# A change to a kernel

A Trainium2 kernel in Tile. Each change is traced through the code before it is run; then its result is given, and at the end why.

## The inputs

From the reference program:

~~~python
D_MODEL = 2048
BATCH = 1
SEQ = 256
DEPTH = 1
N_META = 16
HEAD_DIM = 64
ATTN_WIDTH = D_MODEL // 2
N_HEADS = ATTN_WIDTH // HEAD_DIM
N_KV_HEADS = N_HEADS // 4
KV_GROUP = N_HEADS // N_KV_HEADS
KV_WIDTH = N_KV_HEADS * HEAD_DIM
SSM_WIDTH = D_MODEL - ATTN_WIDTH
SSM_GROUP_CH = 16
SSM_GROUPS = SSM_WIDTH // SSM_GROUP_CH
SSM_STATE = 64
WINDOW = 128
BLOCK = 128
PAD = BLOCK - N_META
D_FF = 4 * D_MODEL
IN_WIDTH = ATTN_WIDTH + 2 * KV_WIDTH + SSM_WIDTH
NORM_EPS = 1e-6
NEG_INF = -1e30
STEP_MIN = 1e-3
STEP_MAX = 1e-1
_first_inputs = first_inputs
_narrow_inputs = first_inputs
GRID_W = 64
CTX_LEN = 256
BRANCH_WIDTH = 1024
N_BRANCH = 3
HY_WIDTH = BRANCH_WIDTH
HY_ORDER = 2
HY_CONV = 3
HY_EMB = 33
HY_BANDS = (HY_EMB - 1) // 2
HY_FILTER_HIDDEN = 64
HY_DECAY_TARGET = 1e-2
HY_FAST_DECAY = 0.3
HY_SLOW_DECAY = 1.5
HG_HEADS = 8
HG_DK = 128
HG_DV = BRANCH_WIDTH // HG_HEADS
HG_FWIDTH = HG_HEADS * HG_DK
HG_WIDTH = HG_HEADS * HG_DV
HG_F_MIN = 1e-30
DN_QK_HEADS = 4
def setup_inputs(seed=0):
    out = dict(first_inputs(seed))
    for name, value in second_inputs(seed + 1).items():
        if name != "x":
            out[name + "_2"] = value
    return out
def setup_inputs(seed=0):
    import zlib
    import numpy as np
    out = dict(_drawn_inputs(seed))
    spreads = {}
    factors = {'ssm_lambda_re': 200.0,
     'c_ctx_2': 2.767,
     'ssm_lambda_im': 28.672,
     'ssm_log_step': 29.92,
     'ssm_b_re': 38.952,
     'ssm_b_im': 39.184,
     'ssm_c_re': 39.288,
     'ssm_c_im': 38.672}
    for name, (base, spread) in spreads.items():
        noise = np.random.default_rng([zlib.crc32(name.encode()), seed]).standard_normal(out[name].shape)
        drawn = base * np.exp(spread * noise) if base else spread * noise
        out[name] = __import__('jax').numpy.asarray(drawn.astype(out[name].dtype))
    for name, factor in factors.items():
        out[name] = (out[name] * factor).astype(out[name].dtype)
    return out
~~~

## The kernel

This version passes the check below. Parts that the changes do not touch are left out, as marked.

~~~python
import math
from contextlib import ExitStack, contextmanager
import numpy as np
import concourse.bass as bass
import concourse.tile as tile
from concourse import mybir
F32 = mybir.dt.float32
F32R = mybir.dt.float32r
I32 = mybir.dt.int32
AF = mybir.ActivationFunctionType
ALU = mybir.AluOpType
AX = mybir.AxisListType
PSUM = bass.MemoryType.PSUM
D = 2048
NT = 256
L1 = 272
RATES = (0.2, 0.3, 0.5, 0.5)
RATE_C = 0.26
MAGIC = 12582912.0
TWO_PI_IN = 6.283185
# ... lines 21 to 27 left out
class Vecs:
    def __init__(self):
        self.parts, self.at, self.n = [], {}, 0
    def add(self, name, a):
        a = np.asarray(a, np.float32)
        if a.shape[0] < 128:
            a = np.concatenate([a, np.zeros((128 - a.shape[0], a.shape[1]), np.float32)], 0)
        self.at[name] = (self.n, self.n + a.shape[1])
        self.parts.append(a)
        self.n += a.shape[1]
def layout(inp):
# ... lines 39 to 41 left out
    rep = lambda row: np.broadcast_to(row.reshape(1, -1), (128, row.size))
# ... lines 43 to 62 left out
    vec.add("sinks", rep(f["attn_sinks"][0]))
    st = lambda a: a.reshape(32, 128).T
    vec.add("lre", st(f["ssm_lambda_re"][0]))
    vec.add("lim", st(f["ssm_lambda_im"][0]))
    vec.add("lst", st(np.repeat(f["ssm_log_step"][0][:, None], 64, 1)))
    bc = {}
    for nm in ("re", "im"):
        b = f["ssm_b_" + nm][0].reshape(32, 2, 64, 16)
        bb = np.zeros((2, 64, 32, 2, 16), np.float32)
        c = f["ssm_c_" + nm][0].reshape(32, 2, 16, 64)
        cc = np.zeros((2, 64, 32, 2, 16), np.float32)
# ... lines 74 to 76 left out
        bc[nm] = (bb.reshape(128, 8, 128), cc.reshape(128, 8, 128))
    out["ssm_bc"] = np.stack([bc["re"][0], bc["im"][0], bc["re"][1], bc["im"][1]], 2).transpose(1, 0, 2, 3)
    w2 = f["w_in_2"][0]
    for nm_, lo, hi in (("ff", 0, 1024), ("fb", 1024, 2048), ("dk", 3072, 3584), ("dv", 3584, 4608),
                        ("hq", 4640, 5664), ("hg", 5664, 6688), ("dq", 6688, 7200), ("dz", 7200, 8224),
                        ("hy", 8224, 11296)):
        out["w2_" + nm_] = pack(w2[:, lo:hi], 8, 256)
# ... lines 84 to 93 left out
    cc = np.zeros((128, 16, 32), np.float32)
# ... lines 95 to 100 left out
    out["hy_w3"] = np.concatenate([f["hy_filt_w3_2"][0], np.zeros((64, 4096), np.float32)], 0)
    fw = np.zeros((128, 128), np.float32)
# ... lines 103 to 109 left out
    for j in range(3):
        vec.add(f"hcw{j}", cols(f["hy_conv_w_2"][0][j]))
    vec.add("hcb", cols(f["hy_conv_b_2"][0]))
    for nm_ in "qkv":
        for j in range(3):
            vec.add(f"dc{nm_}{j}", cols(f[f"dn_conv_{nm_}_2"][0][j]))
    vec.add("hgw", f["hg_norm_w_2"][0][:, None])
    vec.add("dnw", f["dn_norm_w_2"][0][:, None])
    vec.add("alog", np.concatenate([f["dn_a_log_2"][0].reshape(16), np.zeros(16, np.float32)])[:, None])
    vec.add("dtb", np.concatenate([f["dn_dt_bias_2"][0].reshape(16), np.zeros(16, np.float32)])[:, None])
    vec.add("lbl", np.concatenate([cols(f["hg_lb_logits_2"][d, 0]) for d in range(2)], 1))
    out["vecs"] = np.concatenate(vec.parts, 1)
# ... lines 122 to 138 stand in the diff
    i_ = np.arange(128)
    up = (i_[:, None] <= i_[None, :]).astype(np.float32)
    late.add("triu", up)
    late.add("tril", up.T)
    late.add("triu1", up - np.eye(128))
    late.add("tril1", up.T - np.eye(128))
    bm = np.zeros((128, 4, 32))
    for b in range(4):
        bm[32 * b:32 * b + 32, b] = 1
    late.add("blockmask", bm.reshape(128, 128))
    s_, t_ = np.arange(32)[:, None], np.arange(32)[None, :]
    lev = [((s_ // (2 * h)) == (t_ // (2 * h))) & ((s_ // h) % 2 == 0) & ((t_ // h) % 2 == 1) for h in (16, 8, 4, 2, 1)]
    for nm_, tr in (("mcf", False), ("mcb", True)):
        m = np.stack([(l.T if tr else l) for l in lev] + [s_ == t_], 1).astype(np.float32)
        late.add(nm_, np.tile(m.reshape(32, 192), (4, 1)))
    seg = np.zeros((2, 128, 7, 128), np.float32)
    j_ = i_[:, None]
    for li, h in enumerate((64, 32, 16, 8, 4, 2, 1)):
# ... lines 157 to 162 left out
    m_, ff_ = np.arange(128)[:, None], np.arange(128)[None, :]
    ang = [2 * np.pi * ((2 * m_ + e) * (2 * ff_ + 1) % 1024) / 1024 for e in range(2)]
    fwd = [g(a) for a in ang for g in (np.cos, np.sin)]
    out["dft"] = np.stack(fwd + [a.T * (2.0 / 512) for a in fwd], 1)
    L = 256
    t1 = np.linspace(0.0, 1.0, L, dtype=np.float32)[:, None]
    a1 = np.float32(2.0 * math.pi / L) * np.arange(L, dtype=np.float32)[:, None]
    bands = np.linspace(1e-4, 15, 16, dtype=np.float32)[None, :]
    feats = np.concatenate([t1, np.cos(bands * a1), -np.sin(bands * a1)], -1)
    late.add("feats", feats.T)
    deltas = np.abs(np.linspace(math.log(1e-2) / 1.5, math.log(1e-2) / 0.3, 1024, dtype=np.float32))
    out["window"] = np.exp(-t1 * deltas[None, :]).reshape(128, 2, 1024)
    out["cst"] = np.concatenate(cst.parts, 1)
    out["late"] = np.concatenate(late.parts, 1)
    out = {k: np.ascontiguousarray(v, dtype=np.float32) for k, v in out.items()}
    return out, vec.at, (cst.at, late.at)
def emit(tc, I, out, vat, cat):
    nc = tc.nc
    ctx = ExitStack()
    V, A, T = nc.vector, nc.scalar, nc.tensor
    def pool(name, bufs, **kw):
        return ctx.enter_context(tc.tile_pool(name=name, bufs=bufs, **kw))
# ... lines 185 to 204 left out
    def behind(*ins):
        with ExitStack() as es:
            for i in ins:
                es.enter_context(tc.issue_after(i.ins))
            yield
    def dma(out_, in_):
        with band(-1):
            nc.sync.dma_start(out_, in_)
    cst_p = pool("cst", 1)
# ... lines 214 to 220 left out
    tp_p = pool("tp", 2, space=PSUM)
    ps1 = ExitStack()
    sm_p = ps1.enter_context(tc.tile_pool(name="sm1", bufs=1, space=PSUM))
    def tl(p, shape, tag, dt=F32):
        return p.tile(list(shape), dt, name=uid(tag), tag=tag)
    def psum(tag, shape):
        p = {"a": acc_p, "tp": tp_p, "sm": sm_p, "v": sm_p}[tag]
        return p.tile(list(shape), F32, name=uid("ps"), tag=tag)
    cst = tl(cst_p, [128, I["cst"].shape[1]], "cst")
    vec = tl(cst_p, [128, I["vecs"].shape[1]], "vec")
    p2 = ExitStack()
# ... lines 232 to 238 stand in the diff
    nx = tl(s1_p, [128, 2, D], "nx")
    meta = tl(s1_p, [16, D], "meta")
    dma(meta, I["meta"])
    for t in range(2):
        dma(nx[:, t], I["x"][t * 128:(t + 1) * 128])
    dma(cst, I["cst"])
    dma(vec, I["vecs"])
    late = [None]
    def C(name, a=0, b=None):
        src, at = (cst, cat[0]) if name in cat[0] else (late[0], cat[1])
        s, e = at[name]
        return src[:, s + a:(e if b is None else s + b)]
# ... lines 251 to 253 left out
    ident = C("ident")
    ones = C("ones")
    cvals = {}
    def cval(v):
        if v not in cvals:
            t = tl(cst_p, [128, 1], uid("cv"))
            V.memset(t, v)
            cvals[v] = t
        return cvals[v]
# ... lines 263 to 266 left out
    def drain():
        if side[0] is not None:
            for _ in side[0]:
# ... lines 270 to 273 left out
    class Pacer:
        def __init__(self, k, per):
            self.k, self.per, self.left = k, per, per
        def __call__(self, cost):
# ... lines 278 to 280 left out
            return tc.issue_after(subs[min(self.k, len(subs) - 1)].ins)
    def load_w(ap):
        for i in range(2):
            with band(0):
# ... lines 285 to 289 left out
                pace[1] = V.tensor_tensor(out=l, in0=w, in1=h.bitcast(F32), op=ALU.subtract)
                subs.append(pace[1])
# ... lines 292 to 298 left out
    def linear(xh, xl, W, ci, evict, toks=((0, 128), (128, 256)), kb0=0, nkb=None, mid=None):
# ... lines 300 to 302 left out
        def products(t, kb, i, h, l):
            lo, hi = toks[t]
            for j in range(2):
                k = kb * 4 + i * 2 + j
                hs, ls = h[:, j * 512:(j + 1) * 512], l[:, j * 512:(j + 1) * 512]
                mm = T.matmul(acc[t], xh[k][:, lo:hi], hs, start=(k == 0), stop=False)
                if t == 0 and j == 0:
                    prods.append(mm)
                T.matmul(acc[t], xh[k][:, lo:hi], ls, start=False, stop=False)
                T.matmul(acc[t], xl[k][:, lo:hi], hs, start=False, stop=(k == nk - 1))
        for kb in range(nkb):
            held = []
            for i, h, l in load_w(W[ci, kb0 + kb]):
# ... lines 316 to 318 left out
                else:
                    products(0, kb, i, h, l)
                    held.append((i, h, l))
# ... lines 322 to 331 left out
    def linear_t(xh, xl, W, ci, n, evict, mid=None):
# ... lines 333 to 335 left out
        for kb in range(nkb):
            for i, h, l in load_w(W[ci, kb]):
                for c in range(2):
                    for j in range(4):
                        k = kb * 8 + i * 4 + j
                        s = slice(j * 256 + c * 128, j * 256 + (c + 1) * 128)
                        mm = T.matmul(acc[c], h[:, s], xh[k][:, 0:n], start=(k == 0), stop=False)
                        if c == 0 and j == 0:
                            prods.append(mm)
# ... lines 345 to 351 left out
    def split(src, hi, lo, scale=None):
        if scale is None:
            A.activation(out=hi, in_=src, func=AF.Copy)
            V.tensor_tensor(out=lo, in0=src, in1=hi.bitcast(F32), op=ALU.subtract)
        else:
            A.activation(out=hi, in_=src, func=AF.Copy, scale=scale)
            V.scalar_tensor_tensor(out=lo, in0=src, scalar=scale, in1=hi.bitcast(F32),
                                   op0=ALU.mult, op1=ALU.subtract)
# ... lines 360 to 362 left out
    def rstd_of(ss, n, eps, p=128):
        A.activation(out=ss, in_=ss, func=AF.Sqrt, scale=1.0 / n, bias=cval(eps)[:p])
        V.reciprocal(out=ss, in_=ss)
    def norm_tokens(src, dst, ss, junk, p=128):
        A.activation(out=junk[:p], in_=src, func=AF.Square, accum_out=ss)
        rstd_of(ss, D, 1e-6, p)
        V.tensor_scalar(out=dst, in0=src, scalar1=ss, scalar2=None, op0=ALU.mult)
    def transpose_in(src, hi, lo, gcol, k, tag="a"):
        n = sum(p for _, p in src)
        ps = psum(tag, [128, n])
        o = 0
        for ap, p in src:
            T.transpose(ps[:, o:o + p], ap[:, k * 128:(k + 1) * 128], ident[:p, :p])
# ... lines 376 to 378 left out
    def ada_steps(p, row, dst, j0, n):
# ... lines 380 to 382 left out
        for at, (i, j) in enumerate(steps):
            own = wa_p[0] is not None
            if j == 0:
# ... lines 386 to 388 left out
                with ExitStack() as es:
                    if i and own:
                        es.enter_context(tc.issue_after(pace[0].ins))
                    nc.sync.dma_start(cb, I["cvec"][row, i * 1024:(i + 1) * 1024].partition_broadcast(128))
# ... lines 393 to 396 left out
            while at + len(ahead) < min(at + 1 + own, len(steps)):
                i_, j_ = steps[at + len(ahead)]
                w = tl(wa_p[0], [128, 1024], "wa") if own else tl(wr_p, [128, 1024], "w")
                with ExitStack() as es:
                    if own:
                        es.enter_context(tc.issue_after(pace[0].ins))
                    nc.sync.dma_start(w, I["w_ada"][j0 - 32 + j_][:, i_ * 1024:(i_ + 1) * 1024])
                ahead.append(w)
            w = ahead.pop(0)
            with ExitStack() as es:
                if own:
                    es.enter_context(tc.issue_after(pace[1].ins))
# ... lines 409 to 412 left out
        V.tensor_tensor(out=o, in0=part[:, :, 0], in1=part[:, :, 1], op=ALU.add)
        V.tensor_tensor(out=o, in0=o, in1=VC("b_ada", j0, j0 + n), op=ALU.add)
        if j0 <= 64 < j0 + n:
            V.tensor_scalar(out=dst[:, 64:80], in0=dst[:, 64:80], scalar1=1.0, scalar2=None, op0=ALU.add)
    def ada_both(p, dsts):
        cT = tl(p, [128, 16, 32], "cT")
        nc.sync.dma_start(cT.rearrange("p k c -> p (k c)"), I["ccol"])
        A.activation(out=cT, in_=cT, func=AF.Silu)
        for s in range(4):
            ps = psum("tp", [128, 256])
            for k in range(16):
                w = tl(wr_p, [128, 1024], "w")
                nc.sync.dma_start(w, I["w_ada0"][s, k])
# ... lines 426 to 432 left out
            for b in range(2):
                T.transpose(pt[:, b], ev[:, b * 128:(b + 1) * 128], ident)
            pair = lambda a: a.rearrange("p (g b) -> p g b", b=2)
            for r, dst in enumerate(dsts):
# ... lines 437 to 441 left out
    def modulate_in(src, dst, sc, sh, k, ks=None):
        ks = k if ks is None else ks
        ps = psum("a", [128, NT])
        for t in range(2):
            T.transpose(ps[:, t * 128:(t + 1) * 128], src[t][:, ks * 128:(ks + 1) * 128], ident)
        m = tl(stg_p, [128, 512], "stg")
        if k % 2:
            A.activation(out=m[:, :NT], in_=ps, func=AF.Identity, scale=sc, bias=sh)
        else:
            V.tensor_scalar(out=m[:, :NT], in0=ps, scalar1=sc, scalar2=sh, op0=ALU.mult, op1=ALU.add)
        split(m[:, :NT], dst[0][k][:, :NT], dst[1][k][:, :NT])
    junk = tl(s1_p, [128, D], "junk")
    ss = tl(s1_p, [128, 3], "ss")
    norm_tokens(meta, meta, ss[:16, 2:3], junk, 16)
    for t in range(2):
        norm_tokens(nx[:, t], nx[:, t], ss[:, t:t + 1], junk)
    hT = xT_tiles("A", 16, L1)
    for k in range(16):
# ... lines 460 to 466 stand in the diff
    def ts(o, i, s1, op0, s2=None, op1=None):
        if op1 is None:
            V.tensor_scalar(out=o, in0=i, scalar1=s1, scalar2=None, op0=op0)
        else:
            V.tensor_scalar(out=o, in0=i, scalar1=s1, scalar2=s2, op0=op0, op1=op1)
    def tt(o, a, b, op):
        V.tensor_tensor(out=o, in0=a, in1=b, op=op)
    def stt(o, a, s, b, op0, op1):
        V.scalar_tensor_tensor(out=o, in0=a, scalar=s, in1=b, op0=op0, op1=op1)
    def poly(o, xx, coef):
        ts(o, xx, coef[-1], ALU.mult, coef[-2], ALU.add)
        for cf in coef[-3::-1]:
            tt(o, o, xx, ALU.mult)
            ts(o, o, cf, ALU.add)
    def exp_parts(a, nm_):
        n, r, p, q, tmp = (st(f"{nm_}{s}") for s in "nrpqt")
        ac = st(nm_ + "c")
        ts(ac, a, -127.0 * math.log(2.0), ALU.max, 127.4 * math.log(2.0), ALU.min)
        ts(n, ac, 1.0 / math.log(2.0), ALU.mult, MAGIC, ALU.add)
        ts(n, n, MAGIC, ALU.subtract)
        stt(r, n, -0.693359375, ac, ALU.mult, ALU.add)
        stt(r, n, 2.12194440e-4, r, ALU.mult, ALU.add)
        poly(q, r, [1.0] + [1.0 / math.factorial(i) for i in range(2, 9)])
        tt(q, q, r, ALU.mult)
        ni = tl(sp_p, [128, NS], nm_ + "i", I32)
        ts(ni, n, 127.0, ALU.add)
        ts(ni, ni, 23, ALU.logical_shift_left)
        V.tensor_copy(p, ni.bitcast(F32))
        return p, q
    def mexp(a, nm_):
        p, q = exp_parts(a, nm_)
        e = st(nm_ + "e")
        stt(e, q, 1.0, p, ALU.add, ALU.mult)
        m = st(nm_ + "m")
        tt(m, q, p, ALU.mult)
        ts(p, p, 1.0, ALU.subtract)
# ... lines 503 to 505 left out
    delta, _ = mexp(VC("lst"), "es")
    are, th = st("are"), st("th")
    tt(are, lre, delta, ALU.mult)
    tt(th, lim, delta, ALU.mult)
    rdec, em1 = mexp(are, "er")
    n1, b1 = st("n1"), st("b1")
    ts(n1, th, 1.0 / (2 * math.pi), ALU.mult, MAGIC, ALU.add)
    ts(n1, n1, MAGIC, ALU.subtract)
# ... lines 514 to 516 left out
    stt(b1, n1, -c1, th, ALU.mult, ALU.add)
    stt(b1, n1, -c2, b1, ALU.mult, ALU.add)
    stt(b1, n1, -c3, b1, ALU.mult, ALU.add)
    turn = st("turn")
    ts(turn, b1, 1.0 / (2 * math.pi), ALU.mult)
    hb, h2, sn, cs = st("hb"), st("h2"), st("sn"), st("cs")
    ts(hb, b1, 0.5, ALU.mult)
# ... lines 524 to 527 left out
    mr, mi, den, sr, si, t0 = (st(n) for n in ("mr", "mi", "den", "sr", "si", "t0"))
    tt(t0, sn, rdec, ALU.mult)
    tt(mr, t0, sn, ALU.mult)
    stt(mr, mr, -2.0, em1, ALU.mult, ALU.add)
    tt(mi, t0, cs, ALU.mult)
    ts(mi, mi, 2.0, ALU.mult)
    tt(den, lre, lre, ALU.mult)
    tt(t0, lim, lim, ALU.mult)
    tt(den, den, t0, ALU.add)
    V.reciprocal(out=den, in_=den)
    tt(sr, mr, lre, ALU.mult)
    tt(t0, mi, lim, ALU.mult)
    tt(sr, sr, t0, ALU.add)
    tt(sr, sr, den, ALU.mult)
    tt(si, mi, lre, ALU.mult)
# ... lines 543 to 616 stand in the diff
    ride(ada_both(cb_p, (mod, modc)), 2.0)
    uu = []
    for ci in range(4):
        def ev(j, ps):
            u = tl(act_p, [128, L1], f"Bl{8 + ci * 2 + j}")
            A.activation(out=u, in_=ps, func=AF.Copy)
            uu.append(u)
        linear_t(hT[0], hT[1], I["w_u"], ci, L1, ev)
    p3 = ExitStack()
    at_p = p3.enter_context(tc.tile_pool(name="at", bufs=1))
    aw_p = p3.enter_context(tc.tile_pool(name="aw", bufs=2))
    aw1_p = p3.enter_context(tc.tile_pool(name="aw1", bufs=1))
    def head_norm(ps, p, nh, dst):
        sq = tl(aw1_p, [128, 512], "sq")
        s_ = tl(aw_p, [128, 8], "hss")
        A.activation(out=sq[:p, :nh * 64], in_=ps, func=AF.Square)
        V.tensor_reduce(out=s_[:p, :nh], in_=sq[:p, :nh * 64].rearrange("p (h d) -> p h d", d=64),
                        axis=AX.X, op=ALU.add)
# ... lines 635 to 639 left out
        else:
            V.tensor_tensor(out=dst, in0=ps.rearrange("p (h d) -> p h d", d=64),
                            in1=s_[:p, :nh].unsqueeze(2).to_broadcast([p, nh, 64]), op=ALU.mult)
    kp = [[tl(act_p, [128, 192], f"Bh{8 + 4 * t + v}") for v in range(4)] for t in range(2)]
    kp_m = tl(at_p, [16, 4, 192], "kp2")
    kp.append([kp_m[:, v] for v in range(4)])
# ... lines 646 to 649 left out
    kT = [[tl(act_p, [128, L1], f"Bl{v * 2 + h}") for h in range(2)] for v in range(4)]
# ... lines 651 to 653 left out
        A.activation(out=vv[t][:p], in_=ps[:, 256:512], func=AF.Copy)
    linear(hT[0], hT[1], I["w_kv"], 0, ev_kv, toks3)
    def turn_k():
        for v in range(4):
            for h in range(2):
                with band(0):
                    ps = psum("a", [128, L1])
                    for t, (lo, hi) in enumerate(toks3):
                        p = hi - lo
                        T.transpose(ps[:, lo:hi], kp[t][v][:p, 64 - 64 * h:192 - 64 * h], ident[:p, :p])
                    A.activation(out=kT[v][h], in_=ps, func=AF.Copy)
    gq = tl(at_p, [128, 1], "gq")
    stt(gq, VC("qg"), 0.125, VC("kg"), ALU.mult, ALU.mult)
    qT = [tl(act_p, [128, NT], f"Bh{j}") for j in range(8)]
    qn = [tl(cb_p, [128, 2, 8, 64], f"gh{i}") for i in range(2)]
    def turn_q(ci):
        for j in range(4):
            with band(0):
                ps = psum("a", [128, NT])
                for t in range(2):
                    T.transpose(ps[:, t * 128:(t + 1) * 128],
                                qn[ci][:, t, 2 * j:2 * j + 2].rearrange("p h d -> p (h d)"), ident)
                A.activation(out=qT[ci * 4 + j], in_=ps, func=AF.Copy, scale=gq)
    for ci in range(2):
        def ev_q(t, ps):
            head_norm(ps, 128, 8, qn[ci][:, t])
        linear(hT[0], hT[1], I["w_q"], ci, ev_q, ((16, 144), (144, 272)),
               mid=turn_k if ci == 0 else lambda: turn_q(0))
    drain()
    ctxT = xT_tiles("A", 16, NT)
    for i in range(2):
        with band(0):
            cx = []
            for t in range(2):
                c_ = tl(wr_p, [128, 1024], "w")
                nc.sync.dma_start(c_, I["ctx"][t * 128:(t + 1) * 128, i * 1024:(i + 1) * 1024])
                cx.append(c_)
# ... lines 691 to 693 left out
    def spill_t(wname, xT, dst, mid=None, cis=None):
        W = I[wname]
# ... lines 696 to 703 left out
    def spill_i(xT, dst):
        for ci in range(2):
# ... lines 706 to 710 left out
            linear(xT[0], xT[1], I["w2_hi"], ci, ev)
    def spill_ab(xT, dst):
        ps = psum("a", [32, NT])
        with band(0):
            w = tl(wr_p, [128, 1024], "w")
            nc.sync.dma_start(w[:, 0:512], I["w2_ab"][0, 0])
# ... lines 717 to 719 left out
            subs.append(V.tensor_tensor(out=l[:, :512], in0=w[:, :512], in1=h[:, :512].bitcast(F32),
                                        op=ALU.subtract))
        with band(2):
            for k in range(16):
                sl = slice(k * 32, k * 32 + 32)
                mm = T.matmul(ps, h[:, sl], xT[0][k][:, 0:NT], start=(k == 0), stop=False)
                if k == 0:
                    prods.append(mm)
# ... lines 728 to 735 left out
    cd = {n: scratch("c" + n, [r, NT]) for n, r in (("ff", 1024), ("fb", 1024), ("dk", 512), ("dv", 1024), ("ab", 32))}
# ... lines 737 to 743 left out
    def attend(v, t):
        nk = 144 if t == 0 else L1
        dist = C("dist0") if t == 0 else C("dist1")
        S = tl(aw_p, [128, 4, L1], "S")
        for g in range(4):
# ... lines 749 to 752 left out
            stt(S[:, g, :nk], dist, -slope, ps, ALU.mult, ALU.add)
        m = tl(aw_p, [128, 4], "m")
        V.tensor_reduce(out=m, in_=S[:, :, :nk], axis=AX.X, op=ALU.max)
        sk = VC("sinks", v * 4, v * 4 + 4)
        tt(m, m, sk, ALU.max)
        es = tl(aw_p, [128, 4], "es")
        tt(es, sk, m, ALU.subtract)
        A.activation(out=es, in_=es, func=AF.Exp)
        ts(m, m, -1.0, ALU.mult)
        den = tl(aw_p, [128, 4], "den")
        for g in range(4):
            last = A.activation(out=S[:, g, :nk], in_=S[:, g, :nk], func=AF.Exp, bias=m[:, g:g + 1],
                                accum_out=den[:, g:g + 1])
        tt(den, den, es, ALU.add)
        V.reciprocal(out=den, in_=den)
        tt(S[:, :, :nk], S[:, :, :nk], den.unsqueeze(2).to_broadcast([128, 4, nk]), ALU.mult)
        groups = [(0, 16, 2), (16, 144, 0)] + ([(144, 272, 1)] if t else [])
        pts = []
        for i, (lo, hi, _) in enumerate(groups):
            p = hi - lo
            ps = psum("tp", [128, 4, 128])
            for g in range(4):
                T.transpose(ps[:p, g], S[:, g, lo:hi], ident)
            pt = tl(aw1_p, [128, 4, 128], f"pt{i}")
            A.activation(out=pt[:p], in_=ps[:p], func=AF.Copy)
            pts.append(pt)
        o = psum("tp", [128, 2, 128])
        for i, (lo, hi, tv) in enumerate(groups):
# ... lines 781 to 786 left out
        return last
    for c in range(8):
        ssm_tile(c, uu[c])
        last_exp = attend(c // 2, c % 2)
    with behind(last_sin[0], last_exp):
        for c in range(8):
            A.activation(out=gel[c], in_=gel[c], func=AF.Gelu_apprx_tanh)
    mixT = ([], [])
    def chan_norm(src, goff, gname):
        ps = psum("tp", [128, NT])
        for c in range(8):
            sq = tl(aw1_p, [128, 512], "sq")
            A.activation(out=sq[:, :NT], in_=src[c], func=AF.Square)
            T.matmul(ps, ones, sq[:, :NT], start=(c == 0), stop=(c == 7))
        rs = tl(aw_p, [128, NT], "rs")
        A.activation(out=rs, in_=ps, func=AF.Sqrt, scale=1.0 / 1024, bias=cval(1e-6))
        V.reciprocal(out=rs, in_=rs)
        for c in range(8):
            tt(src[c], src[c], rs, ALU.mult)
            mixT[0].append(tl(act_p, [128, NT], f"Bh{goff + c}", F32R))
            mixT[1].append(tl(act_p, [128, NT], f"Bl{goff + c}", F32R))
            split(src[c], mixT[0][-1], mixT[1][-1], VC(gname, c, c + 1))
    spill_t("w2_fb", ctxT, cd["fb"], cis=(0, 1))
    gh = [tl(cb_p, [128, 4, NT], f"gh{i}", F32R) for i in range(2)]
    gh = [gh[c // 4][:, c % 4] for c in range(8)]
    gl = [tl(act_p, [128, NT], f"Bl{8 + c}", F32R) for c in range(8)]
    for c in range(8):
        split(gel[c], gh[c], gl[c])
    for ci in range(4):
        def ev_g(j, ps):
            c = ci * 2 + j
            sg = tl(aw_p, [128, NT], "sg")
            A.activation(out=sg, in_=ps, func=AF.Sigmoid, bias=VC("b_glu", c, c + 1))
            tt(gel[c], sg, gel[c], ALU.mult)
        linear_t(gh, gl, I["w_glu"], ci, NT, ev_g)
    spill_t("w2_fb", ctxT, cd["fb"], cis=(2, 3))
# ... lines 823 to 825 left out
    p2.close()
    ps1.close()
    sm_p = pool("sm", 3, space=PSUM)
    late_p = pool("late", 1)
    late[0] = tl(late_p, [128, I["late"].shape[1]], "late")
    nc.sync.dma_start(late[0], I["late"])
    xres_p = pool("xres", 1)
    x = tl(xres_p, [128, 2, D], "x")
    nc.sync.dma_start(x, I["x"].rearrange("(t p) d -> p t d", p=128))
# ... lines 835 to 842 left out
    h2T = xT_tiles("A", 16, NT)
# ... lines 844 to 849 left out
    for ci in range(4):
# ... lines 851 to 854 left out
        linear(mixT[0], mixT[1], I["w_out"], ci, ev_o)
        if ci:
            turn_h(ci - 1)
    with band(0):
        V.tensor_reduce(out=rs2, in_=ss, axis=AX.X, op=ALU.add)
        rstd_of(rs2, D, 1e-6)
        rsb = tl(st_p, [128, NT], "rsb")
        ps = psum("sm", [128, NT])
        for t in range(2):
            dg = tl(stg_p, [128, 512], "stg")
            ts(dg[:, :128], ident, rs2[:, t:t + 1], ALU.mult)
            T.matmul(ps[:, t * 128:(t + 1) * 128], ones, dg[:, :128], start=True, stop=True)
        A.activation(out=rsb, in_=ps, func=AF.Copy)
    def mlp(xT, Wu, Wd, evd, scale=None, mid=None, after=None):
        for g in range(4):
            hid = ([], [])
            def ev(j, ps):
                r = tl(mw_p, [128, NT], "r")
                A.activation(out=r, in_=ps, func=AF.Relu)
                if scale is not None:
                    tt(r, r, scale, ALU.mult)
                A.activation(out=r, in_=r, func=AF.Square)
                k = len(hid[0])
                hid[0].append(tl(act_p, [128, NT], f"Bh{k}", F32R))
                hid[1].append(tl(act_p, [128, NT], f"Bl{k}", F32R))
# ... lines 880 to 889 left out
    wa_p[0] = es_wa.enter_context(tc.tile_pool(name="wa", bufs=2))
# ... lines 891 to 896 left out
                uT.extend(xT_tiles("A", 16, NT))
# ... lines 898 to 902 left out
    mlp(h2T, I["w_up"], I["w_down"], down_1, scale=rsb,
# ... lines 904 to 907 left out
    tt(lb, VC("lbl"), VC("lbl"), ALU.subtract)
    A.activation(out=lb, in_=lb, func=AF.Exp)
    V.reciprocal(out=omlb, in_=lb)
    tt(lb, lb, omlb, ALU.mult)
    tt(lb, lb, lb, ALU.subtract)
    ts(omlb, lb, -1.0, ALU.mult, 1.0, ALU.add)
    def gla_gates(xs, hb, nh):
        for d, lf, kk, sm in xs:
            A.activation(out=lf, in_=kk, func=AF.Sigmoid)
            A.activation(out=kk, in_=kk, func=AF.Sigmoid, scale=-1.0)
        for d, lf, kk, sm in xs:
            for h in range(nh):
                c = slice(d * 8 + hb + h, d * 8 + hb + h + 1)
                ts(lf[:, h], lf[:, h], omlb[:, c], ALU.mult, lb[:, c], ALU.add)
                ts(kk[:, h], kk[:, h], omlb[:, c], ALU.mult)
            ts(sm, lf, 2.0 ** -50, ALU.min, 2.0 ** 50, ALU.mult)
            ts(sm, sm, 1e-30 * 2.0 ** 50, ALU.max)
            ts(lf, lf, 2.0 ** -50, ALU.max)
        for d, lf, kk, sm in xs:
            A.activation(out=lf, in_=lf, func=AF.Ln)
            A.activation(out=sm, in_=sm, func=AF.Ln)
            tt(lf, lf, sm, ALU.add)
# ... lines 930 to 932 left out
    def excl_scan(o, g, rev, n):
        if rev:
            V.memset(o[:, n - 1:n], 0.0)
            V.tensor_tensor_scan(out=o[:, n - 2::-1], data0=one_b.to_broadcast([128, n - 1]), data1=g[:, n - 1:0:-1],
                                 initial=0.0, op0=ALU.mult, op1=ALU.add)
        else:
            V.memset(o[:, 0:1], 0.0)
            V.tensor_tensor_scan(out=o[:, 1:n], data0=one_b.to_broadcast([128, n - 1]), data1=g[:, 0:n - 1],
                                 initial=0.0, op0=ALU.mult, op1=ALU.add)
    S0g = [scratch("S0g", [128, 1024]) for _ in range(2)]
    def gla_context():
        es = ExitStack()
        p = es.enter_context(tc.tile_pool(name="glac", bufs=1))
        k_p = es.enter_context(tc.tile_pool(name="glak", bufs=2))
        NH = 4
        for hb in range(0, 8, NH):
            v = tl(p, [128, 2, NH * 128], "v")
            dma(v, cd["hi"][:, hb * 128:(hb + NH) * 128].rearrange("(t p) c -> p t c", p=128))
            xs = []
            for d in range(2):
                t3 = [tl(p, [128, NH, NT], f"{n}{d}") for n in ("lf", "kk", "sm")]
                dma(t3[1], heads_of(cd["ff" if d == 0 else "fb"], hb, NH))
                xs.append((d, *t3))
            gla_gates(xs, hb, NH)
            for d, lf, kk, ex in xs:
# ... lines 958 to 961 left out
                so = psum("sm", [128, NH, 128])
                for h in range(NH):
                    ps = psum("tp", [128, 2, 128])
                    for t in range(2):
                        T.transpose(ps[:, t], kk[:, h, t * 128:(t + 1) * 128], ident)
# ... lines 967 to 972 left out
                dma(S0g[d][:, hb * 128:(hb + NH) * 128], sg)
        es.close()
    def place(seq, k):
        return ExitStack() if k is None else tc.issue_after(seq[k].ins)
    def conv_silu(p, o, src, r0, wname, wcol, row, at=None):
        a = tl(p, [128, NT], "cin")
        dma(a, src[r0:r0 + 128])
        w = [VC(f"{wname}{j}", wcol, wcol + 1) for j in range(3)]
        with place(subs, at):
            ts(o, a, w[1], ALU.mult)
        av = a.rearrange("p (r t) -> p r t", t=row)
        ov = o.rearrange("p (r t) -> p r t", t=row)
        stt(ov[:, :, 1:], av[:, :, :-1], w[0], ov[:, :, 1:], ALU.mult, ALU.add)
        stt(ov[:, :, :-1], av[:, :, 1:], w[2], ov[:, :, :-1], ALU.mult, ALU.add)
        A.activation(out=o, in_=o, func=AF.Silu)
        return o
    def l2n(p, pk, xs, scales, at=None):
        n = len(xs)
        ps = psum("sm", [n, NT])
# ... lines 992 to 997 left out
        A.activation(out=r[:n], in_=ps, func=AF.Sqrt, bias=cval(1e-6)[:n])
        V.reciprocal(out=r[:n], in_=r[:n])
# ... lines 1000 to 1006 left out
    def delta_gates(p, pk, src, at=None):
# ... lines 1008 to 1010 left out
        A.activation(out=be, in_=ab, func=AF.Sigmoid)
        ts(ab, ab, VC("dtb")[:32], ALU.add)
        e, q, z = (tl(p, [32, NT], n) for n in ("dge", "dgq", "dgz"))
        A.activation(out=e, in_=ab, func=AF.Abs)
        A.activation(out=e, in_=e, func=AF.Exp, scale=-1.0)
        ts(q, e, 2.0, ALU.add)
        V.reciprocal(out=q, in_=q)
# ... lines 1018 to 1023 left out
        A.activation(out=na, in_=VC("alog")[:32], func=AF.Exp)
        ts(e, e, na, ALU.mult, -1.0, ALU.mult)
        gb = tl(pk, [128, 2, 2, 32], "gb")
        ps = psum("tp", [128, 2, 2, 32])
# ... lines 1028 to 1031 left out
        A.activation(out=gb, in_=ps, func=AF.Copy)
# ... lines 1033 to 1036 left out
        ps = psum("tp", [128, 3, 2, 2, 8])
# ... lines 1038 to 1041 left out
        A.activation(out=ec, in_=ps, func=AF.Exp)
# ... lines 1043 to 1048 left out
    def block_inverse(p, MX, XT, KD, pacer):
        P = 8 * KD
# ... lines 1051 to 1058 left out
        h_ = P // 2
# ... lines 1060 to 1071 left out
        for d in range(2):
            xa, xb = (X, U) if d == 0 else (U, X)
            ps_ = slice(d * h_, (d + 1) * h_)
# ... lines 1075 to 1114 left out
    def delta_heads(p, pk, src, h0, nh, gates, row, S_in, S_out, tb, pacer, at=None):
# ... lines 1116 to 1142 left out
        for d in (1, 0):
            tri = C(("triu", "tril")[d]).unsqueeze(1).to_broadcast([128, 4, 128])
            for hq in range(0, nh, 4):
                gm2 = tl(p, [128, 2, 4, 128], "T4c")
                for c in range(2):
                    hs = slice(d * 8 + h0 + hq, d * 8 + h0 + hq + 4)
# ... lines 1149 to 1154 left out
                    for h in range(4):
                        k = d * KD + (hq + h) * 2 + c
                        jj = (hq + h) // 2
# ... lines 1158 to 1183 left out
        for step in range(2):
            for j in range(nk):
                for d in range(2):
# ... lines 1187 to 1207 left out
                    if full:
                        vb = tb([128, 2, 128], "vb")
                        for h in range(2):
                            A.activation(out=vb[:, h], in_=pv[:, h], func=AF.Copy,
                                         scale=be[:, c, d * 8 + hj + h:d * 8 + hj + h + 1])
# ... lines 1213 to 1238 left out
    def delta_context():
# ... lines 1240 to 1247 left out
        def tb(shape, name):
# ... lines 1249 to 1273 left out
    def branch_in(b, h, ps, w, gate):
# ... lines 1275 to 1277 left out
        g_ = gate if len(ps.shape) == 2 else gate.rearrange("p (m e) -> p m e", e=2)
# ... lines 1279 to 1305 left out
    def delta_x():
# ... lines 1307 to 1314 left out
        def tb(shape, name):
# ... lines 1316 to 1329 left out
    def gla_x():
        es = ExitStack()
        pc = es.enter_context(tc.tile_pool(name="glx", bufs=1))
# ... lines 1333 to 1358 left out
        for h in range(8):
# ... lines 1360 to 1382 left out
            for step in range(2):
                for d in range(2):
# ... lines 1385 to 1395 left out
                    P = tl(p2_, [128, 128], "P")
# ... lines 1397 to 1418 left out
                    for b0 in (0, 64):
                        l_, h_ = slice(b0, b0 + 32), slice(b0 + 32, b0 + 64)
                        if d == 1:
                            l_, h_ = h_, l_
                        pairs.append((l_, h_))
                        T.matmul(F[l_, h_], E[:, 1, l_], qE[:, 1, h_], start=True, stop=True)
                    for i in range(6):
                        for b in range(4):
                            s_ = slice(32 * b, 32 * b + 32)
                            g_ = slice(t * 128 + 32 * b, t * 128 + 32 * b + 32)
# ... lines 1429 to 1460 left out
    def sin_act64(p, o, ps, bias):
        tf = tl(act_p, [64, NT], "g2")
        rr = tl(act_p, [64, NT], "g3")
        b2 = tl(p, [64, 1], "snb")
        ts(b2, bias[:64], 1.0 / (2 * math.pi), ALU.mult)
        A.activation(out=tf, in_=ps, func=AF.Identity, scale=1.0 / (2 * math.pi), bias=b2)
        ts(rr, tf, MAGIC, ALU.add)
        stt(rr, rr, MAGIC, tf, ALU.subtract, ALU.subtract)
        A.activation(out=o[:64], in_=rr, func=AF.Sin, scale=-TWO_PI_IN)
    def hyena_x():
        es = ExitStack()
        pc = es.enter_context(tc.tile_pool(name="hyc", bufs=1))
# ... lines 1473 to 1480 left out
        ps = psum("tp", [64, NT])
# ... lines 1482 to 1485 left out
        ps = psum("tp", [64, NT])
        T.matmul(ps, VC("fw2"), h1, start=True, stop=True)
        sin_act64(p, hid, ps, VC("fb2"))
        def product(ps, f, hi, lo, start, stop):
            T.matmul(ps, dh[:, f], hi, start=start, stop=False)
            T.matmul(ps, dh[:, f], lo, start=False, stop=False)
            T.matmul(ps, dl[:, f], hi, start=False, stop=stop)
# ... lines 1493 to 1591 left out
                yT.extend(xT_tiles("A", 16, NT))
# ... lines 1593 to 1627 left out
    mr = [tl(st_p, [128, 2, 2], "mr") for _ in range(2)]
# ... lines 1629 to 1643 left out
    for c in range(4):
        cs1 = slice(c * 512, (c + 1) * 512)
        gate1 = row_of(grow[0][cs1])
        def ev1(t, ps):
            s_ = x[:, t, cs1]
            g_ = tl(stg_p, [128, 512], "stg")
# ... lines 1650 to 1656 left out
    u2T = xT_tiles("A", 16, NT)
# ... lines 1658 to 1670 left out
    def turn_u2(c):
# ... lines 1672 to 1675 left out
        br = row_of(I["rows"][1][c * 512:(c + 1) * 512])
# ... lines 1677 to 1688 left out
    A.activation(out=rowsr, in_=rows2, func=AF.Copy)
# ... lines 1690 to 1697 left out
    def out_chunk(c, g):
# ... lines 1699 to 1714 left out
        def ev(t, ps):
            s_ = x[:, t, cs]
            g_ = tl(stg_p, [128, 512], "stg")
# ... lines 1718 to 1726 left out
        ps = psum("tp", [64, 2, 128])
# ... lines 1728 to 1733 left out
        A.activation(out=nrT, in_=ps, func=AF.Copy)
# ... lines 1735 to 1756 left out
~~~

## The check

Each version is built for the chip and then run in the instruction-level simulator with its race detector on. The run must end, and the outputs must be finite and agree with the reference within bounds. A version can fail by a data race, a semaphore race, a deadlock, NaN or inf, wrong values, a read of memory that it has not written, or a refusal by the build. The simulator fills memory that was never written with NaN and refuses most reads of bytes that still belong to an earlier tile. Tile gives a tile its slot at its first write; tiles of one tag take their slots in the order in which the code first writes them, while other ready work may be reordered; a deadlock over slots is found when the kernel is built.

## Change 1, to the kernel above

~~~diff
--- before.py
+++ after.py
@@ -122,17 +122,13 @@
     cst, late = Vecs(), Vecs()
     cst.add("ident", np.eye(128))
     cst.add("ones", np.ones((128, 128)))
-    cst.add("tcen", rep(np.arange(L1) - 136.0))
+    cst.add("tcen", rep(np.arange(0, L1, 4) - 136.0))
     q = np.arange(NT)[:, None] + 16
     k = np.arange(L1)[None, :]
     band = (k <= q) & ((q - k < 128) | (k < 16))
     dist = np.where(band, q - k, 1e33)
     cst.add("dist0", dist[:128, :144])
     cst.add("dist1", dist[128:])
-    rm = np.zeros((128, 4))
-    for j in range(4):
-        rm[32 * j:32 * j + 32, j] = 1
-    cst.add("rowmask", rm)
     oc = np.zeros((128, 15))
     oc[:, 7] = 1
     cst.add("onecol", oc)
@@ -232,7 +228,6 @@
     sp_p = p2.enter_context(tc.tile_pool(name="ssmc", bufs=1))
     tab_p = p2.enter_context(tc.tile_pool(name="tab", bufs=2))
     tf_p = p2.enter_context(tc.tile_pool(name="tf", bufs=1))
-    sw_p = p2.enter_context(tc.tile_pool(name="sw", bufs=1))
     cb_p = p2.enter_context(tc.tile_pool(name="cb", bufs=1))
     p1 = ExitStack()
     s1_p = p1.enter_context(tc.tile_pool(name="s1", bufs=1))
@@ -460,7 +455,7 @@
         transpose_in([(meta, 16), (nx[:, 0], 128), (nx[:, 1], 128)], hT[0], hT[1], VC("nmg", k, k + 1), k, "tp")
     p1.close()
     t_p = p2.enter_context(tc.tile_pool(name="t", bufs=3))
-    pr_p = p2.enter_context(tc.tile_pool(name="pr", bufs=6))
+    sw_p = p2.enter_context(tc.tile_pool(name="sw", bufs=1))
     NS = 32
     def st(tag):
         return tl(sp_p, [128, NS], tag)
@@ -543,74 +538,134 @@
     tt(t0, mr, lim, ALU.mult)
     tt(si, si, t0, ALU.subtract)
     tt(si, si, den, ALU.mult)
+    def cst4(tag):
+        return tl(sp_p, [128, 4, NS], tag)
+    pwr, npi, npr, sgr, sgi, nsi = (cst4(n) for n in ("pwr", "npi", "npr", "sgr", "sgi", "nsi"))
+    ts(pwr[:, 0], mr, 1.0, ALU.add)
+    ts(npi[:, 0], mi, -1.0, ALU.mult)
+    def cmul(outr, outi, ar, ai, br, bi):
+        tt(outr, ar, br, ALU.mult)
+        tt(t0, ai, bi, ALU.mult)
+        tt(outr, outr, t0, ALU.subtract)
+        tt(outi, ar, bi, ALU.mult)
+        tt(t0, ai, br, ALU.mult)
+        tt(outi, outi, t0, ALU.add)
+    for q in range(1, 4):
+        h_ = (q - 1) // 2
+        cmul(pwr[:, q], npi[:, q], pwr[:, h_], npi[:, h_], pwr[:, q - 1 - h_], npi[:, q - 1 - h_])
+    ts(npr, pwr, -1.0, ALU.mult)
+    V.tensor_copy(sgr[:, 0], sr)
+    ts(nsi[:, 0], si, -1.0, ALU.mult)
+    for j in range(1, 4):
+        cmul(sgr[:, j], nsi[:, j], sr, nsi[:, 0], pwr[:, j - 1], npi[:, j - 1])
+    ts(sgi, nsi, -1.0, ALU.mult)
+    r4 = st("r4")
+    tt(r4, rdec, rdec, ALU.mult)
+    tt(r4, r4, r4, ALU.mult)
     gel = [tl(act_p, [128, NT], f"g{c}") for c in range(8)]
-    def rotation(s):
-        tf = tl(tf_p, [128, L1], "tf")
-        rr = tl(tf_p, [128, L1], "rr")
-        cos = tl(tab_p, [128, L1], "cos")
-        sin = tl(tab_p, [128, 2, L1], "sin")
-        sc = turn[:, s:s + 1]
-        A.activation(out=tf, in_=C("tcen"), func=AF.Copy, scale=sc)
-        A.activation(out=rr, in_=C("tcen"), func=AF.Identity, scale=sc, bias=cval(MAGIC))
-        stt(rr, rr, MAGIC, tf, ALU.subtract, ALU.subtract)
-        A.activation(out=sin[:, 0], in_=rr, func=AF.Sin, scale=-TWO_PI_IN)
-        A.activation(out=sin[:, 1], in_=rr, func=AF.Sin, scale=TWO_PI_IN)
-        A.activation(out=rr, in_=rr, func=AF.Abs)
+    NK = L1 // 4
+    dec = tl(sp_p, [128, 2, 2, 2, NK], "dec")
+    nc.gpsimd.memset(dec, 0.0)
+    def rotation(c):
+        tf = tl(tf_p, [128, 4, NK], "tf")
+        rr = tl(tf_p, [128, 2, 2 * NK], "rr")
+        cos = tl(tab_p, [128, 2, 2 * NK], "cos")
+        sin = tl(tab_p, [128, 2, 2, 2 * NK], "sin")
+        tt(tf, C("tcen").unsqueeze(1).to_broadcast([128, 4, NK]),
+           turn[:, 4 * c:4 * c + 4].unsqueeze(2).to_broadcast([128, 4, NK]), ALU.mult)
+        tf2, rr2 = tf.rearrange("p g k -> p (g k)"), rr.rearrange("p b k -> p (b k)")
+        A.activation(out=rr2, in_=tf2, func=AF.Identity, bias=cval(MAGIC))
+        stt(rr2, rr2, MAGIC, tf2, ALU.subtract, ALU.subtract)
+        A.activation(out=sin[:, :, 0], in_=rr, func=AF.Sin, scale=-TWO_PI_IN)
+        A.activation(out=sin[:, :, 1], in_=rr, func=AF.Sin, scale=TWO_PI_IN)
+        A.activation(out=rr2, in_=rr2, func=AF.Abs)
         last_sin[0] = A.activation(out=cos, in_=rr, func=AF.Sin, scale=-TWO_PI_IN, bias=cval(math.pi / 2))
         return sin, cos
     last_sin = [None]
     tables = [rotation(0)]
     def ssm_tile(c, u):
-        bcw = tl(sw_p, [128, 4, 4, 32], "bcw")
-        dma(bcw, I["ssm_bc"][c].rearrange("p k (a b) -> p k a b", a=4))
+        bcw = tl(sw_p, [128, 4, 128], "bcw")
+        dma(bcw, I["ssm_bc"][c])
         Br, Bi, Cr, Ci = (bcw[:, i] for i in range(4))
-        sB = {n: tl(sw_p, [128, 4, 32], "sB" + n) for n in ("re", "im")}
-        bt = tl(sw_p, [128, 4, 32], "bt")
-        bc = lambda a: a[:, 4 * c:4 * c + 4].unsqueeze(2).to_broadcast([128, 4, 32])
-        tt(sB["re"], Br, bc(sr), ALU.mult)
-        tt(bt, Bi, bc(si), ALU.mult)
-        tt(sB["re"], sB["re"], bt, ALU.subtract)
-        tt(sB["im"], Bi, bc(sr), ALU.mult)
-        tt(bt, Br, bc(si), ALU.mult)
-        tt(sB["im"], sB["im"], bt, ALU.add)
-        nC = tl(sw_p, [128, 2, 4, 32], "nC")
-        A.activation(out=nC, in_=bcw[:, 2:4], func=AF.Copy, scale=-1.0)
-        nCr, nCi = nC[:, 0], nC[:, 1]
-        ps = psum("sm", [128, 2, 128])
-        for i, nm_ in enumerate(("re", "im")):
-            T.transpose(ps[:, i], sB[nm_].rearrange("p a b -> p (a b)"), ident)
-        lB = tl(sw_p, [128, 4, 2, 128], "lB")
-        for j in range(4):
-            A.activation(out=lB[:, j], in_=ps, func=AF.Copy, scale=C("rowmask", j, j + 1))
+        over = lambda w: w.rearrange("p (g e) -> p g e", g=4)
+        TB = tl(sw_p, [128, 2, 4, 128], "TB")
+        TC = tl(sw_p, [128, 2, 5, 128], "TC")
+        def product(o, x, f):
+            fb = f[:, :, 4 * c:4 * c + 4].unsqueeze(3).to_broadcast([128, 4, 4, 32])
+            tt(o.rearrange("p j (g e) -> p j g e", g=4), over(x).unsqueeze(1).to_broadcast([128, 4, 4, 32]), fb, ALU.mult)
+        def table(o, x0, f0, x1, f1):
+            tb = tl(t_p, [128, 2, 2, 2 * NK], "t").rearrange("p a b k -> p (a b k)")[:, 0:512]
+            tb = tb.rearrange("p (j e) -> p j e", j=4)
+            product(o, x0, f0)
+            product(tb, x1, f1)
+            tt(o, o, tb, ALU.add)
+        table(TB[:, 0], Br, sgr, Bi, nsi)
+        table(TB[:, 1], Br, sgi, Bi, sgr)
+        ps = psum("v", [128, 2, 512])
+        lB = tl(sw_p, [128, 2, 512], "lB")
+        for i in range(2):
+            for j in range(4):
+                T.transpose(ps[:, i, j * 128:(j + 1) * 128], TB[:, i, j], ident)
+            A.activation(out=lB[:, i], in_=ps[:, i], func=AF.Copy)
+        sin, cos = tables.pop(0)
+        if c + 1 < 8:
+            tables.append(rotation(c + 1))
+        v = psum("v", [128, 2, 512])
+        sync = mybir.DependencyInfo(mybir.DependencyClass.Sync, mybir.DependencyReason.DATA)
+        ends = [None, None]
+        for a in range(2):
+            for i in range(2):
+                for j in range(4):
+                    for b in range(2):
+                        g = slice(64 * b + 32 * a, 64 * b + 32 * a + 32)
+                        o = i * 2 * NK + a * NK
+                        mm = T.matmul(v[:, b, o:o + NK], lB[g, i, j * 128:(j + 1) * 128], u[g, 3 - j::4],
+                                      start=(j == 0), stop=(j == 3))
+                        if a and not (i or j):
+                            tc.add_manual_dep(mm.ins, ends[1 - b].ins.name, sync, reason="bank")
+                            tc.add_manual_dep(mm.ins, ends[b].ins.name, sync, reason="bank")
+                        ends[b] = mm
+        v = v[:, :, 0:4 * NK].rearrange("p b (i k) -> p b i k", i=2)
+        cos2 = cos.unsqueeze(2).to_broadcast([128, 2, 2, 2 * NK])
+        z, t1 = (tl(t_p, [128, 2, 2, 2 * NK], "t") for _ in range(2))
+        tt(z, v, cos2, ALU.mult)
+        tt(t1, v[:, :, ::-1], sin, ALU.mult)
+        tt(z, z, t1, ALU.add)
+        for b in range(2):
+            A.activation(out=dec[:, b, :, :, 1:], in_=r4[:, 4 * c + 2 * b:4 * c + 2 * b + 2].unsqueeze(1).unsqueeze(3)
+                         .to_broadcast([128, 2, 2, NK - 1]), func=AF.Copy)
+        z1 = z.rearrange("p b i k -> p (b i k)")
+        V.tensor_tensor_scan(out=z1, data0=dec.rearrange("p b i a k -> p (b i a k)"), data1=z1, initial=0.0,
+                             op0=ALU.mult, op1=ALU.add)
+        A.activation(out=TC[:, 0, 0], in_=Cr, func=AF.Copy)
+        A.activation(out=TC[:, 1, 0], in_=Ci, func=AF.Copy, scale=-1.0)
+        table(TC[:, 0, 1:5], Cr, pwr, Ci, npi)
+        table(TC[:, 1, 1:5], Cr, npi, Ci, npr)
+        hs, t2 = (tl(t_p, [128, 2, 2, 2 * NK], "t") for _ in range(2))
+        tt(hs, z, cos2, ALU.mult)
+        tt(t2, z[:, :, ::-1], sin, ALU.mult)
+        tt(hs, hs, t2, ALU.subtract)
+        kps = psum("sm", [128, 4, 32])
+        for i in range(2):
+            for g in range(4):
+                g_ = slice(32 * g, 32 * g + 32)
+                T.matmul(kps[g_], TB[:, i, 0, g_], TC[:, i, 0:4, g_], start=(i == 0), stop=(i == 1))
+        KT = tl(sw_p, [128, 4, 32], "KT")
+        A.activation(out=KT, in_=kps, func=AF.Copy)
         yps = psum("sm", [128, NT])
-        terms = []
-        for j in range(4):
-            terms.append([])
-            s = 4 * c + j
-            sin, cos = tables.pop(0)
-            if s + 1 < NS:
-                tables.append(rotation(s + 1))
-            v = psum("v", [128, 2, 512])[:, :, 0:L1]
+        y4 = yps.rearrange("p (k q) -> p k q", q=4)
+        u4 = u.rearrange("p (k q) -> p k q", q=4)[:, 4:]
+        for t in range(4):
+            for g in range(4):
+                g_ = slice(32 * g, 32 * g + 32)
+                T.matmul(y4[g_, :, t:], KT[g_, t], u4[g_, :, 0:4 - t], start=(t == 0), stop=False)
+        for q in range(4):
             for i in range(2):
-                T.matmul(v[:, i], lB[:, j, i], u, start=True, stop=True)
-            cos2 = cos.unsqueeze(1).to_broadcast([128, 2, L1])
-            z, t1 = (tl(t_p, [128, 2, L1], "t") for _ in range(2))
-            tt(z, v, cos2, ALU.mult)
-            tt(t1, v[:, ::-1], sin, ALU.mult)
-            tt(z, z, t1, ALU.add)
-            r = rdec[:, s:s + 1].to_broadcast([128, L1])
-            for i in range(2):
-                V.tensor_tensor_scan(out=z[:, i], data0=r, data1=z[:, i], initial=0.0, op0=ALU.mult, op1=ALU.add)
-            pc, ps_ = (tl(pr_p, [128, 2, NT], "pr") for _ in range(2))
-            tt(pc, z[:, :, 16:], cos2[:, :, 16:], ALU.mult)
-            tt(ps_, z[:, :, 16:], sin[:, 0:1, 16:].to_broadcast([128, 2, NT]), ALU.mult)
-            for i, (pr, w) in enumerate(((pc[:, 0], Cr), (pc[:, 1], nCi), (ps_[:, 0], nCi), (ps_[:, 1], nCr))):
-                terms[-1].append((w[:, j], pr))
-            if j % 2:
-                for i in range(4):
-                    for jj in (j - 1, j):
-                        w, pr = terms[jj][i]
-                        T.matmul(yps[32 * jj:32 * jj + 32, :], w, pr, start=(i == 0), stop=(i == 3))
+                for g in range(4):
+                    g_ = slice(32 * g, 32 * g + 32)
+                    o = (g % 2) * NK
+                    T.matmul(y4[g_, :, q], TC[:, i, q + 1, g_], hs[:, g // 2, i, o + 3:o + NK - 1], start=False,
+                             stop=(q == 3 and i == 1))
         stt(gel[c], u[:, 16:], VC("ssm_d", c, c + 1), yps, ALU.mult, ALU.add)
     modc = tl(cb_p, [128, 32], "modc")
     mod = tl(cst_p, [128, 96], "mod")
~~~

### Trace

1. The diff, hunk by hunk.
 - Layout: `tcen` goes from 272 columns to 68 (`np.arange(0, L1, 4) - 136`); `rowmask` goes.
 - Pools: `sw_p` opens after `p1.close()`; `pr_p` goes.
 - Setup: `pwr npi npr sgr sgi nsi` as [128,4,32], `r4`, and `dec` [128,2,2,2,68] with a gpsimd memset.
 - `rotation(c)`: four state tiles per call, tags `tf rr cos sin`.
 - `ssm_tile`: tables `TB`, `TC`, `lB`, `KT` in `sw`; PSUM tag `v` twice (transposes, then products), tag `sm` twice (`kps`, `yps`); 32-row matmuls; manual dependencies; one scan of 544 elements.

2. Is a step of 4 consistent? `tcen` is 4k-136 for k=0..67, times `turn`, the turns per single step, so each column advances four steps. The decay `r4` is rdec squared twice. Both describe λ^4 with NK=68.

3. Powers. `pwr[:,0]` = mr+1 and mr = -2·sn²·r + em1 = Re λ - 1, so it is Re λ; `npi[:,0]` = -Im λ. q=1: h_=0, λ·λ. q=2: h_=0 with index 1, λ³. q=3: h_=1 with index 1, λ⁴. `cmul` never writes its own inputs. `sgr, nsi` at j are the conjugate form of s·λ^j, using `pwr[:, j-1]` = λ^j. `sgi` is the negation. The signs hold.

4. Tables. `table(TB[:, 0], Br, sgr, Bi, nsi)` = Re(B s λ^j); `TB[:, 1]` = Br·sgi + Bi·sgr = Im. `TC[:, 0, t]` = Cr·pwr + Ci·npi = Re(Cλ^t); `TC[:, 1, t]` = Cr·npi + Ci·npr = -Im(Cλ^t). Slot 0 holds Cr and -Ci. Shapes: o is [128,4,4,32], x broadcasts over j, f over e; three free dims each. `tb` takes 512 of a 544-float tile. `bcw` [128,4,128] matches `ssm_bc[c]`, whose stacked and transposed shape is (8,128,4,128).

5. Does the block input use the right samples? `u[g, 3 - j::4]` for j=0 is 3,7,..,271 (68 elements) and for j=3 is 0,4,..,268 (68). So v[k] = Σ λ^j B s u[4k+3-j], the state increment at time 4k+3. The lhsT `lB[g, i, ...]` is [32,128]: transposing `TB[:, i, j]` puts channel 32g+e on the partition. Group 64b+32a is state tile 4c+2b+a, the same pairing the old `rowmask` made.

6. PSUM flags in `v`. Bank b receives groups (a,i) at columns i·136 + a·68. Inside one bank the order is a=0,i=0,j=0..3; then i=1; then a=1. Each group ends before the next `start` clears the bank's bits; the interleaving over b is between banks. Columns 0..271 are all written before `tt(z, v, cos2, ...)`.

7. Can row tiles collide in `v`? At a=0, row tiles 0 and 64 go to banks 0 and 1. At a=1, row tiles 32 and 96 enter those banks. The Trainium skill's PSUM page says different row tiles must not write one bank × quadrant at once, and queue order alone does not separate them. The first a=1 matmul of b=0 gets `Sync` dependencies on `ends[1]` and `ends[0]`, both from a=0. The b=1 one gets them on the b=0 matmul just issued and on its own bank's last. Later a=1 matmuls follow in the same bank's order. All edges point backwards, so no cycle arises.

8. Reuse of tag `v` (one slot). `ps` is read by two copies to `lB` before `v` is first written; `v` is released by the two `tt`s before the next tile's `ps`. Nothing holding one needs the other.

9. Rotation. `rr` = round(tf) - tf, so `sin[:, :, 0]` is +sin and index 1 is -sin. z = v·cos + v[::-1]·sin is v·e^{-iθ}. On the way out, hs_re = z_re cos - z_im sin and hs_im = z_im cos + z_re sin, which is e^{+iθ}. Layout: tf (g k) with g=2b+a flattens to b,(a k), which matches v's b,i,(a k) and `cos2`.

10. Scan. `dec` order is b,i,a,k; z1 order is b,i,(a k): both 544. `dec[..., 0]` is zero from the memset and never rewritten, so each of the eight rows restarts. The activation writes 67 columns from `r4[:, 4c+2b : +2]`, whose last axis is a. The shape [128,2,2,67] matches the destination.

11. Output indices. State column o+3+m is time 15+4m; `o + 3:o + NK - 1` gives 64 columns, m=0..63. y[16+4m+q] needs Cλ^{q+1} times it: `TC[:, i, q + 1]`, with q=3 using slot 4 of 5. Local part: K_t = Cλ^t·B, and `y4[g_, :, t:]` takes `u4[g_, :, 0:4 - t]`, i.e. output q from input q-t. `u4` is 68-4=64 blocks starting at time 16. The sum is complete, with no term twice.

12. Flags in `kps` and `yps`. Each g is its own 32-partition quadrant, and `start` clears only that one. In `yps`, t=0 covers all 256 columns per quadrant, and everything after accumulates. `kps` has i=0 start and i=1 stop.

13. Do the diagonal tiles in `yps` collide? Row tile 32g writes quadrant g only, and four such may run together in one bank. The quoted vendor rule speaks of row tiles and one bank, without quadrants; the skill's measured collision is in one bank × quadrant, and its stated rule guards by bank × quadrant. No two different 32-row tiles share a quadrant here. The later K=128 matmuls into quadrant g use rows that include 32g..32g+31, so they are not a disjoint row tile. This remains the weakest place, as no dependency is written there.

14. Slots. Tag `t`, three buffers, order tb, tb, z, t1, tb, tb, hs, t2. The live peak is z, hs, t2 = 3. tb3 enters with z live and t1 finished. `sin`/`cos` have two buffers: the current tile and c+1. `sm`: `kps` is copied to `KT` before `yps` is written. No slot cycle found.

15. Space. `sw` goes from 8704 B to 2048+4096+5120+4096+512 = 15872 B; `pr` frees 12288 B; `sp` gains 3072+128+2176 = 5376 B; `cst` loses 832 B. Net is -576 B after p1 closes, and lower still while p1 is open. `t`, `tab`, `tf` keep their bytes.

16. Operands. Matmul operand starts 0/32/64/96 with K=32 are named legal; gpsimd touches only SBUF; PSUM writes are fp32; each VectorE op has at most one PSUM input. Left-out users of `rowmask` or `pr_p` cannot be checked.

17. Weighing. Arithmetic, indices, flags, slots and space all close. The riskiest new access is concurrent row tiles: in `v` it is closed by `tc.add_manual_dep(mm.ins, ends[b].ins.name, sync, ...)`, in `yps` by the distinct quadrants `y4[g_, ...]`. The forecast is a pass, with a bank conflict as the leading alternative.

Verdict before the run: it passes the check (chance of passing: 78 in 100).

### Result

The version failed with a data race.

~~~text
PsumBankConflict: PSUM bank conflict (core 0): PE WRITE(ps717_3918) and the earlier PE WRITE(ps717_3918) both use PSUM bank 5, partitions 0-31, and nothing orders them: the earlier instruction is PE instruction #257 and engine PE is only synchronized with PE instructions through #232. PSUM collision: two Tensor Engine matmuls from different row tiles (stationary operands at SBUF partitions 0 and 32, tiling mode 32x128) write the same PSUM bank quadrant (partitions 0-127 and 0-127) without ordering. The PE array runs different row tiles of one tiling mode concurrently; on trn2 this is NRT error 1004 (PSUM_COLLISION) at 4 or more fp32 columns per matmul and silently wrong sums at 1-2 columns.
Prior Instruction I-3933 :  PE Matmult out=[dt.float32@ps717_3918_set+136:[[1024, 128], [1, 68]]] in=[dt.float32@Bl8140_652_set:[[272, 32], [4, 68]], dt.float32@lB712_3896_set+896:[[1024, 32], [1, 128]]] start_tensor_calc=False stop_tensor_calc=True tile_size=(32, 128) tile_position=(0, 0) 
Current Instruction I-3935 :  PE Matmult out=[dt.float32@ps717_3918_set+68:[[1024, 128], [1, 68]]] in=[dt.float32@Bl8140_652_set+8707:[[272, 32], [4, 68]], dt.float32@lB712_3896_set+32768:[[1024, 32], [1, 128]]] start_tensor_calc=True stop_tensor_calc=False tile_size=(32, 128) tile_position=(32, 0) 
~~~

## Trying a fix

Step 7 named this hazard but trusted the manual edges. I-3933 is a=0, i=1, j=3, b=0 (row tile 0, +136); I-3935 opens a=1, b=0 (row tile 32, +68). PE is synchronized only through #232, short of #257, so those edges gave no effective wait. Reading a=0's columns on VectorE supplies it.

~~~diff
--- before.py
+++ after.py
@@ -612,6 +612,7 @@
             tables.append(rotation(c + 1))
         v = psum("v", [128, 2, 512])
-        sync = mybir.DependencyInfo(mybir.DependencyClass.Sync, mybir.DependencyReason.DATA)
-        ends = [None, None]
+        vk = v[:, :, 0:4 * NK].rearrange("p b (i k) -> p b i k", i=2)
+        cos2 = cos.unsqueeze(2).to_broadcast([128, 2, 2, 2 * NK])
+        z, t1 = (tl(t_p, [128, 2, 2, 2 * NK], "t") for _ in range(2))
         for a in range(2):
             for i in range(2):
@@ -620,15 +621,9 @@
                         g = slice(64 * b + 32 * a, 64 * b + 32 * a + 32)
                         o = i * 2 * NK + a * NK
-                        mm = T.matmul(v[:, b, o:o + NK], lB[g, i, j * 128:(j + 1) * 128], u[g, 3 - j::4],
-                                      start=(j == 0), stop=(j == 3))
-                        if a and not (i or j):
-                            tc.add_manual_dep(mm.ins, ends[1 - b].ins.name, sync, reason="bank")
-                            tc.add_manual_dep(mm.ins, ends[b].ins.name, sync, reason="bank")
-                        ends[b] = mm
-        v = v[:, :, 0:4 * NK].rearrange("p b (i k) -> p b i k", i=2)
-        cos2 = cos.unsqueeze(2).to_broadcast([128, 2, 2, 2 * NK])
-        z, t1 = (tl(t_p, [128, 2, 2, 2 * NK], "t") for _ in range(2))
-        tt(z, v, cos2, ALU.mult)
-        tt(t1, v[:, :, ::-1], sin, ALU.mult)
+                        T.matmul(v[:, b, o:o + NK], lB[g, i, j * 128:(j + 1) * 128], u[g, 3 - j::4],
+                                 start=(j == 0), stop=(j == 3))
+            ka = slice(a * NK, (a + 1) * NK)
+            tt(z[:, :, :, ka], vk[:, :, :, ka], cos2[:, :, :, ka], ALU.mult)
+        tt(t1, vk[:, :, ::-1], sin, ALU.mult)
         tt(z, z, t1, ALU.add)
         for b in range(2):
~~~

The first half of z reads both banks after every a=0 matmul; the a=1 writes share those banks with another engine's read and so wait for it, which orders them after row tiles 0 and 64. The later start clears bits, not data. Tag t keeps its first-write order, and no space is added. The remaining risks are bank-level tracking of disjoint columns, and a conflict in yps or a numeric fault hidden so far. A pass is more likely. Chance of passing: 80 in 100.

The patched version passed the check.

The run confirms that the hazard is gone; the version was not run on a chip. The added `tt(z[:, :, :, ka], ...)` reads both banks between the row tiles, and the race detector accepts that order. It cures the fault. It orders somewhat more than needed, since each bank's second row tile also waits for the other bank's first. The block tables and row selection stay. Other row tiles, in `yps`, needed no mending.

## Why change 1 failed

The deciding rule, in the Trainium skill's PSUM page and in the message, is that different row tiles of one tiling mode must not write one bank quadrant unsynchronized. With M=128 each matmul writes all four quadrants. A chip would be harmed: the skill gives error 1004 from 4 fp32 columns up, and here there are 68. Before the change, `T.matmul(v[:, i], lB[:, j, i], u, ...)` used all 128 rows.

The trace in hindsight. Step 7 failed. It found the hazard, cited the right rule, and closed it with "gets `Sync` dependencies on `ends[1]` and `ends[0]`", taking the class name for a completion wait. Checking that edges point backwards excludes a cycle but orders no completion. Both ends sit on TensorE, where Tile gives a pair queue order only, not enough across row tiles. The failing loop had no other engine between the a=0 and a=1 matmuls to carry a wait; the patched version puts VectorE there. Step 17 repeated the error in its closing line.

The b=1 pair, row tiles 64 and 96, has the same form; the message does not report it, and the same multiply covers it. Step 13's worry about `yps` is not a fault the runs showed: those lines also stand in the patched version, each 32-row tile in its own quadrant. The vendor's rule is worded per bank.

To carry over. When a matmul is cut into row tiles of one tiling mode that write one PSUM bank quadrant, do not accept a same-engine manual dependency as a completion wait; check that each bank quadrant receives a single row tile of that mode, or that a real wait, such as one through another engine's read of the bank, or an explicit drain separates them.
